# A change to a kernel

A Trainium2 kernel in raw Bass. Each change is traced through the code before it is run; then its result is given, and at the end why.

## The inputs

From the reference program:

~~~python
D_MODEL = 1024
BATCH = 1
SEQ = 512
DEPTH = 2
DEC_BATCH = 8
DEC_SEQ = 8
PAST_LEN = 1024
PAGE_SIZE = 128
HEAD_DIM = 64
N_HEADS_FOX = D_MODEL // (2 * HEAD_DIM)
N_HEADS_DIFF = D_MODEL // (4 * HEAD_DIM)
DIFF_VDIM = 2 * HEAD_DIM
FOX_WIDTH = N_HEADS_FOX * HEAD_DIM
DIFF_QK_WIDTH = N_HEADS_DIFF * 2 * HEAD_DIM
DIFF_V_WIDTH = N_HEADS_DIFF * DIFF_VDIM
L0_KV_WIDTH = FOX_WIDTH + DIFF_QK_WIDTH
N_HEADS_DSA = D_MODEL // HEAD_DIM
N_KV_DSA = N_HEADS_DSA // 4
IDX_HEADS = 4
IDX_DIM = 64
TOPK_MAX = 256
D_FF = ((8 * D_MODEL + 3 * 256 - 1) // (3 * 256)) * 256
ROPE_THETA = 10000.0
Q_BLOCK = 128
LAMBDA_INIT = 0.8 - 0.6 * math.exp(-0.3 * 0)
FORGET_BIAS_CENTER = 2.0
EPS = 1e-6
L0_WIDTHS = (FOX_WIDTH, FOX_WIDTH, FOX_WIDTH, N_HEADS_FOX, DIFF_QK_WIDTH, DIFF_QK_WIDTH, DIFF_V_WIDTH)
L1_WIDTHS = (N_HEADS_DSA * HEAD_DIM, N_KV_DSA * HEAD_DIM, N_KV_DSA * HEAD_DIM, IDX_HEADS * IDX_DIM, IDX_DIM, IDX_HEADS)
kernel_name = 'hybrid_fox_diff_dsa_step'
~~~

The reference program's inputs, by name, type and shape:

~~~text
x_prompt: float32 [1, 512, 1024]
x_sample: float32 [8, 8, 1024]
cache_l0_k: float32 [80, 128, 1024]
cache_l0_v: float32 [80, 128, 1024]
cache_l0_logf: float32 [80, 128, 8]
cache_l1_k: float32 [80, 128, 4, 64]
cache_l1_v: float32 [80, 128, 4, 64]
cache_l1_kidx: float32 [80, 128, 64]
page_table: int32 [8, 8]
attn_norm0: float32 [1024]
w_in0: float32 [1024, 3080]
b_f0: float32 [8]
qn_fox0: float32 [64]
kn_fox0: float32 [64]
qn_diff0: float32 [64]
kn_diff0: float32 [64]
lam_q1_0: float32 [64]
lam_k1_0: float32 [64]
lam_q2_0: float32 [64]
lam_k2_0: float32 [64]
subln0: float32 [128]
w_out0: float32 [1024, 1024]
ffn_norm0: float32 [1024]
w_gate0: float32 [1024, 2816]
w_up0: float32 [1024, 2816]
w_down0: float32 [2816, 1024]
attn_norm1: float32 [1024]
w_in1: float32 [1024, 1860]
qn_dsa1: float32 [64]
kn_dsa1: float32 [64]
w_out1: float32 [1024, 1024]
ffn_norm1: float32 [1024]
w_gate1: float32 [1024, 2816]
w_up1: float32 [1024, 2816]
w_down1: float32 [2816, 1024]
~~~

## The kernel

This version passes the check below. Parts that the changes do not touch are left out, as marked.

~~~python
from contextlib import ExitStack
import math
import numpy as np
import concourse.bass as bass
from concourse import mybir
P = 128
D_MODEL, SEQ, DEC_BATCH, DEC_SEQ = 1024, 512, 8, 8
PAST_LEN, PAGE_SIZE, HEAD_DIM = 1024, 128, 64
N_PAGES = PAST_LEN // PAGE_SIZE
SAMP = DEC_BATCH * DEC_SEQ
TOK = SEQ + SAMP
WIDE = TOK + SAMP
PT = SEQ // P
NT = PT + 1
KC = D_MODEL // P
D_FF = ((8 * D_MODEL + 3 * 256 - 1) // (3 * 256)) * 256
FC = D_FF // P
HALF = HEAD_DIM // 2
FOX = D_MODEL // (2 * HEAD_DIM)
# ... lines 20 to 23 left out
KEYS = PAST_LEN + DEC_SEQ
BANK = 512
# ... lines 26 to 33 left out
AX = mybir.AxisListType.X
# ... lines 35 to 38 left out
ds = bass.ds
# ... lines 40 to 42 left out
    shape = list(ap.shape)
# ... lines 44 to 46 left out
    cols, at = [], {}
# ... lines 48 to 51 left out
        at[name] = (sum(c.shape[1] for c in cols), a.shape[1])
# ... lines 53 to 82 left out
class Steps:
    def __init__(self, eng, sem, before=0):
        self.eng, self.sem, self.before, self.n = eng, sem, before, 0
    def ok(self, ins):
        self.n += 1
        return ins.then_inc(self.sem, 1)
    def wait(self):
        self.eng.wait_ge(self.sem, self.before + self.n)
# ... lines 91 to 95 left out
        self.K, self.tiles, self.issued, self.counts, self.landed = K, [], 0, [0, 0], []
# ... lines 97 to 134 left out
    def ready(self, eng, n, more=0):
# ... lines 136 to 164 left out
        self.nc, self.K, self.gain, self.rows_ready, self.banks = nc, K, gain, rows_ready, banks
        names = ("squared", "mean_ok", "rstd_ok", "scaled", "turned", "out_act", "out_dve", "gain_in")
        self.S = {x: K.sem(f"{tag}_{x}") for x in names}
        sb = lambda name, shape: mem.enter_context(nc.sbuf_tensor(f"{tag}_{name}", shape, F32))
# ... lines 169 to 226 left out
        for u, src, hi, _, _ in self.pieces(t):
# ... lines 228 to 230 left out
        for u, src, hi, lo, below in self.pieces(t):
# ... lines 232 to 237 left out
    rows_in = [K.sem(f"rows_landed_{t}") for t in range(NT)]
    const, small = K.sem("const_landed"), K.sem("small_landed")
# ... lines 240 to 253 left out
        block = mem.enter_context(nc.Block())
# ... lines 255 to 270 left out
        def _(act):
            for t in range(NT):
                norm.square_of(act, t)
            norm.out_hi(act, 0)
            norm.out_hi(act, 1)
            W.hi(act, 0)
            for t in range(2, NT):
                norm.out_hi(act, t)
        @block.gpsimd
        def _(pool):
            pool.wait_ge(const, 16)
            for t in range(NT):
                norm.root_of(pool, t)
# ... lines 284 to 295 left out
            dve.tensor_copy(K.ident_bf[:, :], K.c("ident"))
# ... lines 297 to 299 left out
        def _(pe):
            pe.wait_ge(const, 16)
            for t in range(NT):
                norm.turn(pe, t)
# ... lines 304 to 318 left out
def project(nc, K, parts, tag, side=None):
    names = ("multiplied", "squared", "mean_ok", "rstd_ok", "gained", "psum_free", "roped", "scaled", "turned",
             "tables", "turned_out", "copied", "chain", "copies_stored", "passed", "lower_out", "whole")
    S = {n: K.sem(f"{tag}_{n}") for n in names}
# ... lines 323 to 360 left out
        for n, _ in p.tiles[:-1]:
# ... lines 362 to 366 left out
        for n, _ in p.tiles[:-1] if t == 0 else p.tiles[-1:] if t == NT - 1 else ():
# ... lines 368 to 376 left out
    with ExitStack() as mem:
        sb = lambda name, shape: mem.enter_context(nc.sbuf_tensor(f"{tag}_{name}", shape, F32))
# ... lines 379 to 398 left out
        block = mem.enter_context(nc.Block())
# ... lines 400 to 405 left out
        def _(sp):
            tiles = [n for p in parts for n, _ in p.tiles]
            for i, n in enumerate(tiles):
                W.load_up_to(sp, n + 2)
                if gates is not None:
                    gates.sync(sp, i)
            if gates is not None:
                gates.end_sync(sp)
# ... lines 414 to 539 left out
        def _(dve):
            s = Steps(dve, S["chain"])
# ... lines 542 to 603 left out
            def rotate(i, src):
# ... lines 605 to 621 left out
                if p.heads == 5 * HEAD_DIM:
                    for e in range(2):
                        at, other = (p.heads - HEAD_DIM + x * HALF for x in (e, 1 - e))
# ... lines 625 to 664 left out
class ForgetGates:
    CUTS = (0, 2 * P, TOK)
    def __init__(self, nc, K, mem, rows):
        self.nc, self.K, self.rows = nc, K, rows
# ... lines 669 to 671 left out
        self.S = {n: K.sem("gates_" + n) for n in names}
        self.S["pages_in"] = nc.alloc_semaphore(name="gates_pages_in")
        sb = lambda name, shape, dt=F32: mem.enter_context(nc.sbuf_tensor("gates_" + name, shape, dt))
        self.w_hi, self.w_lo = sb("w_hi", [P, KC, FOX], F32R), sb("w_lo", [P, KC, FOX], F32R)
        self.low, self.e = sb("low", [P, NT, FOX]), sb("e", [P, NT, FOX])
        pages = sb("pages", [P, PAGE_SIZE * FOX])
# ... lines 678 to 684 left out
        bank = K.ps[:, 5, :]
# ... lines 686 to 691 left out
    def tensor(self, pe, slot):
        K, S = self.K, self.S
# ... lines 694 to 704 left out
        if slot == 4:
            pe.wait_ge(S["copied"], 2)
            for t in range(NT):
                n, half = rows_of(t), int(t * P >= self.CUTS[1])
                at = t * P - self.CUTS[half]
# ... lines 710 to 728 left out
        K, S = self.K, self.S
# ... lines 730 to 745 left out
        K = self.K
# ... lines 747 to 753 left out
        K, S = self.K, self.S
        s = self.chain = Steps(dve, S["chain"])
# ... lines 756 to 768 left out
        K, S, s = self.K, self.S, self.chain
# ... lines 770 to 823 left out
        K, S, scr = self.K, self.S, self.K.fox_rows
# ... lines 825 to 839 left out
def prompt_attention(nc, K, tag, q_at, k_at, v_at, gates, mask, mixed, sample_top=None, early_keys=None, retired=(), prompt_top=None):
    names = ("scored", "shifted", "exped", "summed", "scaled", "blended", "turned_0", "turned_1", "out_0", "out_1",
             "weighed", "read_out", "finished", "chain")
    S = {n: K.sem(f"{tag}_{n}") for n in names}
# ... lines 844 to 849 left out
    with ExitStack() as mem:
        sb = lambda name, shape: mem.enter_context(nc.sbuf_tensor(f"{tag}_{name}", shape, F32))
        probs = sb("probs", [P, 3, 2, SEQ])
        probs_t = sb("probs_t", [P, 3, 2, SEQ])
        minus, total, scale = (sb(x, [P, 2 * n]) for x in ("minus", "total", "scale"))
        block = mem.enter_context(nc.Block())
        O, R = K.ps[:, 6, :], K.ps[:, 7, :]
# ... lines 857 to 861 left out
        def _(pe):
            def scores(u):
# ... lines 864 to 892 left out
            def weigh(u):
# ... lines 894 to 923 left out
        def _(act):
            def exps(u):
# ... lines 926 to 930 left out
                for i in range(2):
                    act.activation(keys_of(u, i), K.ps[:, 2 * (u % 2) + i, 0:width(u)], ACT.Exp,
                                   bias=minus[:, 2 * u + i:2 * u + i + 1],
                                   accum_out=total[:, 2 * u + i:2 * u + i + 1]).then_inc(S["exped"], 1)
# ... lines 935 to 943 left out
            def finish(u):
                p, qt = units[u]
                if qt == PT - 1:
                    act.wait_ge(S["weighed"], u + 1)
                    act.activation(K.att[:, p, 0:SEQ], O, ACT.Copy)\
                       .then_inc(S["finished"] if mixed(p) else S["read_out"], 1)
# ... lines 950 to 958 left out
            def _(pool):
                for lo, hi in number_runs(retired):
                    pool.sem_clear(range(lo, hi))
                for u, (p, _) in enumerate(units):
                    if mixed(p):
                        pool.wait_ge(S["exped"], 2 * u + 1)
                        pool.wait_ge(S["summed"], u + 1)
                        pool.tensor_scalar(keys_of(u, 0), keys_of(u, 0), scale[:, 2 * u:2 * u + 1], None, ALU.mult)\
                            .then_inc(S["scaled"], 1)
        @block.vector
        def _(dve):
            s = Steps(dve, S["chain"])
# ... lines 971 to 978 left out
            def sums(u):
                dve.wait_ge(S["exped"], 2 * u + 2)
                dve.reciprocal(scale[:, 2 * u:2 * u + 2], total[:, 2 * u:2 * u + 2]).then_inc(S["summed"], 1)
                if mixed(units[u][0]):
                    dve.wait_ge(S["summed"], u + 1)
                    s.ok(dve.tensor_scalar(scale[:, 2 * u + 1:2 * u + 2], scale[:, 2 * u + 1:2 * u + 2],
                                           K.minus_lam[:, 0:1], None, ALU.mult))
# ... lines 986 to 991 left out
            def finish(u):
                p, qt = units[u]
                if not mixed(p) and qt == PT - 1:
                    dve.wait_ge(S["read_out"], n_plain[u + 1] // PT)
                    dve.wait_ge(S["weighed"], u + 1)
                    dve.tensor_tensor(K.att[:, p, 0:SEQ], K.att[:, p, 0:SEQ], R, ALU.mult).then_inc(S["finished"], 1)
# ... lines 998 to 1010 left out
        def _(sp):
            if early_keys is not None:
                early_keys.load(sp)
            if sample_top is not None:
                sample_top.store(sp)
class EarlyKeys:
    def __init__(self, K, tag, cache_k, first_at):
        self.K, self.cache_k = K, cache_k
        self.k_in = [K.sem(f"{tag}_k_in_{j}") for j in range(N_PAGES)]
# ... lines 1020 to 1022 left out
        self.pages = [(K.kt0[:, :], raw)[j // 4][:, (j % 4) * width:(j % 4 + 1) * width] if first_at is None else
                      raw[:, first_at + j * width:first_at + (j + 1) * width] for j in range(N_PAGES)]
# ... lines 1025 to 1031 left out
        self.K, self.views, self.squares, self.banks = K, views, squares, banks
        names = ("squared", "summed", "mean_ok", "rstd_ok", "spread", "normed")
        self.S = {x: K.sem(f"{name}_{x}") for x in names}
        self.n = len(views)
        self.per = squares[0].shape[1] // P
        self.sums = sums[:, 0:self.n * self.per]
# ... lines 1038 to 1081 left out
def sample_attention(nc, K, tag, cache_k, cache_v, new_v, row_bias, bias_sel, width, chunks, fill_q, new_k, new_mask,
                     coef, out, early=None):
# ... lines 1084 to 1086 left out
    S = {n: K.sem(f"{tag}_{n}") for n in names}
    k_in = [K.sem(f"{tag}_k_in_{j}") for j in range(N_PAGES)] if early is None else early.k_in
    v_in = [K.sem(f"{tag}_v_in_{j}") for j in range(N_PAGES)]
# ... lines 1090 to 1093 left out
    rows4 = [slice(32 * i, 32 * i + 32) for i in range(4)]
    group_chunks = [(2 * i, 2 * i + 1) if chunks == KC else (i // 2,) for i in range(4)]
    vw = width // 4
    with ExitStack() as mem:
        sb = lambda name, shape: mem.enter_context(nc.sbuf_tensor(f"{tag}_{name}", shape, F32))
        kslot = sb("kslot", [P, N_PAGES, width])
        vslot = sb("vslot", [P, N_PAGES, width])
        kt = [half.rearrange("p (c n) -> p c n", n=BANK)[:, 0:chunks, :] for half in (K.kt0[:, :], K.w_raw.rearrange("p a n -> p (a n)"))]
        qz = sb("qz", [P, chunks, P])
        vnew = sb("vnew", [DEC_SEQ, width])
        bias = mem.enter_context(nc.sbuf_tensor(f"{tag}_bias", [DEC_SEQ, KEYS], bias_sel.dtype))
        knew = sb("knew", [P, chunks, DEC_SEQ])
        snew = sb("snew", [P, DEC_SEQ])
        probs = sb("probs", [P, KEYS])
        pt = sb("pt", [P, N_PAGES, P])
        ptn = sb("ptn", [DEC_SEQ, P])
        st = sb("st", [P, 10])
        o_sb = sb("o_sb", [P, max(vw, P)])
# ... lines 1112 to 1121 left out
        block = mem.enter_context(nc.Block())
        SC, NEWS, NEWT, O = K.ps[:, 2:4, :], K.ps[:, 4, 0:DEC_SEQ], K.ps[0:DEC_SEQ, 4, P:2 * P], K.ps[:, 7, 0:vw]
        OT = K.ps[:, 4, 2 * P:4 * P].rearrange("p (x n) -> p x n", x=2)
# ... lines 1125 to 1130 left out
        def _(sp):
# ... lines 1132 to 1134 left out
            def load_k(b, ids, pages_of):
                for j in pages_of:
                    i = [n for n, (pages, _) in enumerate(units) if j in pages][-1]
                    sp.wait_ge(S["turned_dve"] if i % 2 else S["turned_act"], b * half_units + i // 2 + 1)
                    sp.dma_start(kslot[:, j, :], cache_k[ds(ids[j], 1), :, :].rearrange("a k d -> (a k) d"))\
                      .then_inc(k_in[j], 16)
# ... lines 1141 to 1143 left out
            def load_v(b, ids, pages_of):
                if pages_of[0] == 0:
                    sp.wait_ge(S["weighed"], b + 1)
                    sp.dma_start(vnew[:, :], new_v(b)).then_inc(S["new_v_in"], 16)
                    if is_first(b) and early.kt_elsewhere:
                        sp.wait_ge(S["scored"], 4)
                for j in pages_of:
                    sp.dma_start(vslot[:, j, :], cache_v[ds(ids[j], 1), :, :].rearrange("a k d -> (a k) d"))\
                      .then_inc(v_in[j], 16)
            ids = page_ids(0)
# ... lines 1154 to 1156 left out
            for b in range(LAST):
# ... lines 1158 to 1163 left out
                ids = next_ids
            load_v(LAST, ids, range(N_PAGES))
        @block.tensor
        def _(pe):
            def turn_k(b, which):
                for i in which:
                    pages, cs = units[i]
                    for j in pages:
                        pe.wait_ge(k_in[j], b * 16 + 16)
                    pe.wait_ge(S["kt_dve"] if i % 2 else S["kt_act"], b * half_units + i // 2 + 1)
                    for x, (j, c) in enumerate((j, c) for c in cs for j in pages):
                        page = early.pages[j] if is_first(b) else kslot[:, j, :]
                        ins = pe.transpose(K.ps[:, i % 2, x * P:(x + 1) * P], page[:, c * P:(c + 1) * P], K.c("ident"))
                    ins.then_inc(S["turned_dve"] if i % 2 else S["turned_act"], 1)
            def score_groups(dst, bias_row, keys_at):
                pe.matmul(dst, bias_sel, bias_row, start=True, stop=True)
                for x in range(len(group_chunks[0])):
                    for i in range(4):
                        c = group_chunks[i][x]
                        ins = pe.matmul(dst[rows4[i], :], qz[:, c, rows4[i]], keys_at(c), start=False,
                                        stop=True, skip_group_check=True)
                ins.then_inc(S["scored"], 1)
            def scores(b):
                pe.wait_ge(S["q_ok"], b + 1)
                pe.wait_ge(S["bias_in"], b * 16 + 16)
                for g in range(2):
                    pe.wait_ge(S["kt_act"], (b * 2 + g + 1) * (half_units // 2) + 1)
                    pe.wait_ge(S["kt_dve"], (b * 2 + g + 1) * (half_units // 2) + 1)
                    if g == 1:
                        pe.wait_ge(S["o_read"], b + 1)
                    score_groups(SC[:, g, :], bias[:, g * BANK:(g + 1) * BANK], lambda c: (kt_first if is_first(b) else kt)[g][:, c, :])
                score_groups(NEWS, bias[:, PAST_LEN:KEYS], lambda c: knew[:, c, :])
            def turn_probs(b):
                for g in range(2):
                    pe.wait_ge(S["exped"], b * 3 + (1, 3)[g])
                    for j in range(4):
                        ins = pe.transpose(K.ps[:, 5 + g, j * P:(j + 1) * P],
                                           probs[:, (4 * g + j) * P:(4 * g + j + 1) * P], K.c("ident"))
                    if g == 1:
                        ins = pe.transpose(NEWT, probs[:, PAST_LEN:KEYS], K.c("ident"))
                    ins.then_inc(S["pt_turned"], 1)
            def weigh(b):
                pe.wait_ge(S["new_v_in"], b * 16 + 16)
                pe.wait_ge(S["o_copied"], b + 1)
                pe.wait_ge(S["pt_act"], b + 1)
                pe.wait_ge(S["pt_dve"], b + 1)
                for j in range(N_PAGES):
                    pe.wait_ge(v_in[j], b * 16 + 16)
# ... lines 1212 to 1217 left out
                ins.then_inc(S["weighed"], 1)
            def turn_o(b):
                pe.wait_ge(S["o_copied"], b + 2)
                for x in range(0, vw, P):
                    ins = pe.transpose(OT[:, x // P, :], o_sb[:, x:x + P], K.c("ident"))
                ins.then_inc(S["o_turned"], 1)
            pe.sem_inc(S["turned_act"], half_units)
            pe.sem_inc(S["turned_dve"], half_units)
            pe.sem_inc(S["weighed"], 1)
            pe.sem_inc(S["scored"], 1)
            pe.sem_inc(S["o_read"], 1)
# ... lines 1229 to 1248 left out
        def kt_out(eng, i, b):
            pages, cs = units[i]
            g = pages[0] // 4
            eng.wait_ge(S["turned_dve"] if i % 2 else S["turned_act"], (b + 1) * half_units + i // 2 + 1)
            j0 = pages[0] % 4
            dst = (kt_first if is_first(b) else kt)[g][:, cs[0]:cs[-1] + 1, j0 * P:(j0 + len(pages)) * P]
            src = K.ps[:, i % 2, :].rearrange("p (c n) -> p c n", c=len(cs))
            if i % 2:
                eng.tensor_copy(dst, src).then_inc(S["kt_dve"], 1)
            else:
                eng.activation(dst, src, ACT.Copy).then_inc(S["kt_act"], 1)
        @block.scalar
        def _(act):
            if subln is not None:
                subln.square(act)
            act.sem_inc(S["kt_act"], 1)
# ... lines 1265 to 1268 left out
            def exps(b):
                act.wait_ge(S["shifted"], b + 1)
                for x, (c0, c1, src) in enumerate(((0, BANK, SC[:, 0, :]), (BANK, PAST_LEN, SC[:, 1, :]),
                                                   (PAST_LEN, KEYS, snew[:, :]))):
                    act.activation(probs[:, c0:c1], src, ACT.Exp, bias=st[:, 3:4], accum_out=st[:, 4 + x:5 + x])\
                       .then_inc(S["exped"], 1)
            def probs_out(b):
                act.wait_ge(S["pt_turned"], b * 2 + 1)
                act.activation(pt[:, 0:4, :], K.ps[:, 5, :].rearrange("p (j n) -> p j n", j=4), ACT.Copy)\
                   .then_inc(S["pt_act"], 1)
            keys(0, range(len(units)))
            with act.Fori(0, LAST) as b:
                act.wait_ge(S["scored"], b * 3 + 4)
# ... lines 1282 to 1290 left out
        def _(pool):
            if subln is not None:
                subln.root(pool)
        @block.vector
        def _(dve):
            s0 = Steps(dve, S["chain"])
            s0.ok(dve.memset(qz[:, :, :], 0.0))
            dve.memset(o_sb[:, :], 0.0)
            s0.wait()
            dve.sem_inc(S["kt_dve"], 1)
            dve.sem_inc(S["o_copied"], 1)
            STEPS = 7 + (0 if coef is None else 1)
            def queries(b):
                dve.tensor_copy(knew[:, :, :], new_k[:, :, ds(b * DEC_SEQ, DEC_SEQ)])
                fill_q(dve, qz, b, S["q_ok"])
# ... lines 1306 to 1309 left out
            def shift(b, s):
                for g in range(2):
                    dve.wait_ge(S["scored"], b * 3 + 2 + g)
                    s.ok(dve.tensor_reduce(st[:, g:g + 1], SC[:, g, :], AX, ALU.max))
                dve.wait_ge(S["scored"], b * 3 + 4)
                if new_mask is None:
                    s.ok(dve.tensor_copy(snew[:, :], NEWS))
                else:
                    s.ok(dve.tensor_tensor(snew[:, :], NEWS, new_mask, ALU.add))
                s.wait()
                s.ok(dve.tensor_reduce(st[:, 2:3], snew[:, :], AX, ALU.max))
                s.wait()
                dve.tensor_reduce(st[:, 3:4], st[:, 0:3], AX, ALU.max, negate=True).then_inc(S["shifted"], 1)
            def weights(b, s):
                dve.wait_ge(S["exped"], b * 3 + 3)
                s.ok(dve.tensor_reduce(st[:, 7:8], st[:, 4:7], AX, ALU.add))
                s.wait()
                s.ok(dve.reciprocal(st[:, 8:9], st[:, 7:8]))
                s.wait()
                if coef is not None:
                    s.ok(dve.tensor_scalar(st[:, 9:10], st[:, 8:9], coef, None, ALU.mult))
                    s.wait()
            def probs_out(b, s):
                dve.wait_ge(S["pt_turned"], b * 2 + 2)
                s.ok(dve.tensor_copy(ptn[:, :], NEWT))
                assert s.n == STEPS
                dve.tensor_copy(pt[:, 4:8, :], K.ps[:, 6, :].rearrange("p (j n) -> p j n", j=4))\
                   .then_inc(S["pt_dve"], 1)
                s.wait()
            def o_out(b):
                dve.wait_ge(S["weighed"], b + 2)
                dve.tensor_scalar(o_sb[:, 0:vw], O, st[:, 8:9] if coef is None else st[:, 9:10], None, ALU.mult)\
                   .then_inc(S["o_copied"], 1)
            def finish(b):
                dve.wait_ge(S["o_turned"], b + 1)
                out(dve, OT, b).then_inc(S["o_read"], 1)
            queries(0)
            keys(0, range(half_units))
            if subln is not None:
                subln.mean(dve)
            keys(0, range(half_units, len(units)))
            if subln is not None:
                subln.apply(dve)
            with dve.Fori(0, LAST) as b:
                s = Steps(dve, S["chain"], b * STEPS + 1)
                shift(b, s)
                keys(b + 1, stretch[0][:4])
                weights(b, s)
                keys(b + 1, stretch[0][4:])
                probs_out(b, s)
                queries(b + 1)
                keys(b + 1, stretch[1])
                o_out(b)
                keys(b + 1, stretch[2])
                finish(b)
                keys(b + 1, stretch[3])
            s = Steps(dve, S["chain"], LAST * STEPS + 1)
            shift(LAST, s)
            weights(LAST, s)
# ... lines 1369 to 1374 stand in the diff
    hi_ok, lo_ok = (K.sem(f"{tag}_{x}") for x in ("hi_ok", "lo_ok")) if split else (None, None)
    late, last_tile = W.take_late(), tiles[-1][-1][0]
    W.leave(last_tile + 2)
    n_passed = 0
    for half in range(2):
        for tile, _ in tiles[half][:-1]:
            n_passed += 1
            W.used[tile] = (passed, n_passed)
        W.used[tiles[half][-1][0]] = (multiplied, NT * (half + 1))
    def rows_ready(eng, t):
        eng.wait_ge(added, NT + t + 1)
    with ExitStack() as mem:
        norm = None if gain is None else NormToFeatures(nc, K, mem, gain, tag + "n", rows_ready, (2, 3, 4))
        heads = None
        if subln:
            square = mem.enter_context(nc.sbuf_tensor(f"{tag}_square", [P, DIFF * SAMP], F32))
            heads = HeadNorm(K, f"{tag}_heads", [K.att[:, 4:8, SEQ:TOK]], [square[:, :]], K.ps[:, 7, :],
                             [K.ps[:, 6, :]])
        block = mem.enter_context(nc.Block())
        @block.sync
        def _(sp):
            if norm is not None:
                norm.load_gain(sp)
            W.load_up_to(sp, last_tile + 3)
            if store is not None:
                for t in range(NT):
                    rows_ready(sp, t)
                    store(sp, t)
        @block.tensor
        def _(pe):
            for half in range(2):
                first, last = tiles[half][0][1][0], tiles[half][-1][1][-1]
                for tile, chunks in tiles[half]:
                    W.ready(pe, tile)
                    hi, lo = (x[:, 0:len(chunks) * BANK].rearrange("p (k n) -> p k n", n=BANK)
# ... lines 1410 to 1436 left out
        def _(act):
            if heads is not None:
                heads.square(act)
            if split:
                for c in range(KC):
                    act.activation(K.feat_hi[:, c, 0:SEQ], K.att[:, c, 0:SEQ], ACT.Copy).then_inc(hi_ok, 1)
                if heads is not None:
                    heads.done(act)
                act.activation(K.feat_hi[:, :, SEQ:TOK], K.att[:, :, SEQ:TOK], ACT.Copy).then_inc(hi_ok, 1)
# ... lines 1446 to 1458 left out
        def _(pool):
            if heads is not None:
                heads.root(pool)
            if norm is not None:
                for t in range(NT):
                    norm.root_of(pool, t)
        @block.vector
        def _(dve):
# ... lines 1467 to 1481 left out
            def add(item):
# ... lines 1483 to 1485 left out
                if t == PT:
                    dve.tensor_tensor(dst, dst, K.ps[0:SAMP, item % 8, :], ALU.add).then_inc(upper, 1)
                    dve.wait_ge(upper, half + 1)
                    dve.tensor_tensor(dst, dst, K.ps[SAMP:2 * SAMP, item % 8, :], ALU.add).then_inc(added, 1)
                else:
                    dve.tensor_tensor(dst, dst, K.ps[:, item % 8, :], ALU.add).then_inc(added, 1)
# ... lines 1492 to 1511 left out
def gate_up(nc, K, tag, act_hi, act_lo, first, n_chunks, pages=None):
    S = {n: K.sem(f"{tag}_{n}") for n in ("multiplied", "silu_ok", "up_ok", "hi_ok", "chunk_ok")}
# ... lines 1514 to 1521 left out
    with ExitStack() as mem:
        silu = mem.enter_context(nc.sbuf_tensor(f"{tag}_silu", [P, 2, 2, H], F32))
        prod = mem.enter_context(nc.sbuf_tensor(f"{tag}_prod", [P, 2, 2, H], F32))
        block = mem.enter_context(nc.Block())
# ... lines 1526 to 1531 left out
        def at(buf, n, stride, first, count):
# ... lines 1533 to 1537 left out
        def _(sp):
            if pages is not None:
                total = DEC_BATCH * N_PAGES
                for n in range(n_chunks):
                    W.load_up_to(sp, first + n + 2)
                    pages.load(sp, total * n // n_chunks, total * (n + 1) // n_chunks)
            W.load_up_to(sp, first + n_chunks + 2)
# ... lines 1545 to 1561 left out
        def _(act):
            def step(n, x, i):
# ... lines 1564 to 1572 left out
                act.activation(at(act_hi, n, WIDE, 0, TOK), flat(x), ACT.Copy).then_inc(S["hi_ok"], 1)
# ... lines 1574 to 1601 left out
class SampleTop:
    HALVES = 2 * (K_SAMPLE // 8)
    def __init__(self, nc, K, mem):
        self.K = K
        self.scores = mem.enter_context(nc.sbuf_tensor("sample_scores", [SAMP, KEYS], F32))
# ... lines 1607 to 1624 left out
        self.K = K
# ... lines 1626 to 1628 left out
        K = self.K
# ... lines 1630 to 1633 left out
class PromptTop:
    ROUNDS = K_PROMPT // 8
    WITH_SCORES = 5
    def __init__(self, nc, K, mem):
        self.K = K
        self.prompt = mem.enter_context(nc.sbuf_tensor("select_prompt", [P, 3, SEQ], F32))
        self.best = mem.enter_context(nc.sbuf_tensor("select_best", [P, 3, 8], F32))
        self.views = [self.prompt[:, qt - 1, 0:(qt + 1) * P] for qt in range(1, PT)]
        self.chain, self.mask_ok = K.sem("select_chain"), K.sem("select_mask_ok")
# ... lines 1643 to 1647 left out
        for _ in range(count):
# ... lines 1649 to 1664 left out
    def masks(self, dve):
        K = self.K
# ... lines 1667 to 1672 left out
def score_keys(nc, K, top, sample_top, kidx_pages):
    names = ("kidx_turned", "kt_ok", "p_scored", "p_relu", "p_ok", "s_scored", "s_relu", "s_mixed", "chain",
             "weights_in", "weights_out", "q_ok", "mix_ok")
    S = {n: K.sem("scores_" + n) for n in names}
    GROUP = 4
    with ExitStack() as mem:
        sb = lambda name, shape: mem.enter_context(nc.sbuf_tensor("scores_" + name, shape, F32))
        relu = sb("relu", [P, 4, SEQ])
        kt = sb("kt", [P, DEC_BATCH, 4, P])
# ... lines 1682 to 1685 left out
        block = mem.enter_context(nc.Block())
        p_units = [(qt, h) for qt in range(1, PT) for h in range(IDXH)]
        U = len(p_units)
        NEWS, NEWO = K.ps[:, 0, 0:DEC_SEQ], K.ps[0:32, 3, 0:DEC_SEQ]
        @block.sync
        def _(sp):
            sp.dma_start(K.idx_weights, K.wi[0:SAMP, PT, :]).then_inc(S["weights_out"], 16)
            sp.wait_ge(S["weights_out"], 16)
            by = K.idx_weights.rearrange("(g b q) h -> b h q g", g=2, b=GROUP)
            with nc.allow_non_contiguous_dma(reason="256 words"):
                for b in range(GROUP):
                    for h in range(IDXH):
                        at = 32 * b + DEC_SEQ * h
                        sp.dma_start(wt[at:at + DEC_SEQ, :], by[b, h]).then_inc(S["weights_in"], 16)
        @block.tensor
        def _(pe):
# ... lines 1702 to 1715 left out
            def scores(g):
# ... lines 1717 to 1773 left out
        def _(dve):
            s = Steps(dve, S["chain"])
            for half in range(2):
                for par in range(2):
                    src = K.qi[par * HEAD_DIM:(par + 1) * HEAD_DIM, :, SEQ:TOK].rearrange(
# ... lines 1779 to 1782 left out
            dve.sem_inc(S["q_ok"], 1)
            for u, (qt, h) in enumerate(p_units):
                w = (qt + 1) * P
                dst, src, wh = top.prompt[:, qt - 1, 0:w], relu[:, u % 4, 0:w], K.wi[:, qt, h:h + 1]
                dve.wait_ge(S["p_relu"], u + 1)
                if h == 0:
                    dve.tensor_scalar(dst, src, wh, None, ALU.mult).then_inc(S["p_ok"], 1)
# ... lines 1790 to 1795 left out
            for qt in range(1, PT):
                at = top.prompt[:, qt - 1, qt * P:(qt + 1) * P]
# ... lines 1798 to 1802 left out
            def rows(g):
                dve.wait_ge(S["s_mixed"], g + 1)
                now = slice(32 * g, 32 * g + 32)
# ... lines 1806 to 1811 left out
            s.wait()
            top.s.wait()
class Results:
    def __init__(self, K):
        self.K, self.done = K, K.sem("results_stored")
    def store(self, sp, t):
        K = self.K
        dst = K.y_prompt[0, t * P:(t + 1) * P, :] if t < PT else K.y_sample.rearrange("b t d -> (b t) d")
# ... lines 1820 to 1822 left out
def two_layers(nc, K):
# ... lines 1824 to 1844 left out
    def tok_rows(prompt, sample, c0, c1):
        def at(t):
# ... lines 1847 to 1864 left out
    with ExitStack() as layer:
        sb = lambda mem, name, shape: mem.enter_context(nc.sbuf_tensor(name, shape, F32))
        qs, ks = sb(layer, "qs0", [P, KC, SAMP]), sb(layer, "ks0", [P, KC, SAMP])
        K.logf = sb(layer, "logf", [P, NT, FOX])
        with ExitStack() as pr:
# ... lines 1870 to 1897 left out
            early = EarlyKeys(K, "s0", K.cache_l0_k, None)
# ... lines 1899 to 1904 left out
        def fill_q0(dve, qz, b, ok):
# ... lines 1906 to 1911 left out
            ins.then_inc(ok, 1)
        def out0_fn(dve, OT, b):
            now = ds(b * DEC_SEQ + SEQ, DEC_SEQ)
# ... lines 1915 to 1930 left out
    with second as layer:
        sb = lambda mem, name, shape: mem.enter_context(nc.sbuf_tensor(name, shape, F32))
        qs, ks = sb(layer, "qs1", [P, KC, SAMP]), sb(layer, "ks1", [P, 2, SAMP])
        vs = sb(layer, "vs1", [SAMP, 256])
        with ExitStack() as pr:
# ... lines 1936 to 1942 left out
            parts = [Part(l1["idx"], 324, 320, None, True,
# ... lines 1944 to 1947 left out
                          copies=[(slice(320, 324), lambda t: K.wi[0:rows_of(t), t, :], None, None,
                                   lambda dve, dst, src, s: dve.tensor_scalar(dst, src, SCALE * IDXH ** -0.5, None,
                                                                              ALU.mult))]),
                     Part(l1["kv"], 512, 256, 5, True,
                          stores=[(slice(0, 256), tok_rows(K.p_l1_k, K.s_l1_k, 0, 256))],
                          turns=[(plain(j), to(kp, ks, j), 1.0) for j in range(2)],
                          copies=[(slice(256, 512), lambda t: vp[:, t, :] if t < PT else vs[:, :],
                                   tok_rows(K.p_l1_v, K.s_l1_v, 0, 256), tok_rows(K.p_l1_v, K.s_l1_v, 0, 256), None)])]
# ... lines 1956 to 1959 left out
            project(nc, K, parts[:1], "pi")
            score_keys(nc, K, top, sample_top, kidx_pages)
            project(nc, K, parts[1:], "p1", side=top)
            early = EarlyKeys(K, "s1", K.cache_l1_k.rearrange("n k g d -> n k (g d)"), 2 * BANK)
            prompt_attention(
                nc, K, "a1", q_at=lambda p, i, qt: qp[half_rows(i), p, qt * P:(qt + 1) * P],
                k_at=lambda p, i: kp[half_rows(i), p // 4, :],
                v_at=lambda p, i, j: vp[:, j, (p // 4 * 2 + i) * HEAD_DIM:(p // 4 * 2 + i + 1) * HEAD_DIM],
                gates=False, mask=K.mask, mixed=lambda p: False, sample_top=sample_top, prompt_top=top, early_keys=early)
        def fill_q1(dve, qz, b, ok):
            for half in range(2):
                rows = slice(half * HEAD_DIM, (half + 1) * HEAD_DIM)
                for g in range(2):
                    col = (8 * g + 4 * half) * DEC_SEQ
                    dst = qz[rows, g, col:col + 4 * DEC_SEQ].rearrange("p (r q) -> p r q", r=4)
                    ins = dve.tensor_copy(dst, qs[rows, 4 * g:4 * g + 4, ds(b * DEC_SEQ, DEC_SEQ)])
            ins.then_inc(ok, 1)
        def out1_fn(dve, OT, b):
            o = OT[0:HEAD_DIM, 0, :].rearrange("p (g a r q) -> p g a r q", g=2, a=2, r=4)
            now = ds(b * DEC_SEQ + SEQ, DEC_SEQ)
            for half in range(2):
# ... lines 1981 to 1991 stand in the diff
    runs = []
    for n in sorted(h.num for h in sems):
        if runs and runs[-1][1] == n:
            runs[-1][1] = n + 1
        else:
            runs.append([n, n + 1])
    return runs
def renew_semaphores(nc, K):
    runs = number_runs(K.phase_sems)
    with nc.Block() as block:
        @block.gpsimd
        def _(pool):
            for lo, hi in runs:
                pool.sem_clear(range(lo, hi))
    for h in K.phase_sems:
        nc.release_semaphore(h)
    K.phase_sems = []
def build(nc, ins, outs, const_in):
    with ExitStack() as ctx:
        sb = lambda name, shape, dt=F32: ctx.enter_context(nc.sbuf_tensor(name, shape, dt))
        K = Kernel()
        K.x_prompt, K.x_sample, K.cache_l0_k = ins["x_prompt"], ins["x_sample"], ins["cache_l0_k"]
        K.cache_l0_v, K.cache_l0_logf, K.cache_l1_k = ins["cache_l0_v"], ins["cache_l0_logf"], ins["cache_l1_k"]
        K.cache_l1_v, K.cache_l1_kidx, K.page_table = ins["cache_l1_v"], ins["cache_l1_kidx"], ins["page_table"]
        K.b_f0, K.subln0, K.w_in0 = ins["b_f0"], ins["subln0"], ins["w_in0"]
        K.w_out0, K.w_gate0, K.w_up0 = ins["w_out0"], ins["w_gate0"], ins["w_up0"]
        K.w_down0, K.w_in1, K.w_out1 = ins["w_down0"], ins["w_in1"], ins["w_out1"]
        K.w_gate1, K.w_up1, K.w_down1 = ins["w_gate1"], ins["w_up1"], ins["w_down1"]
        flat = lambda x: x.rearrange("b t d -> (b t) d")
        heads_flat = lambda x: x.rearrange("b t g d -> (b t) (g d)")
        K.y_prompt, K.y_sample = outs["y_prompt"], outs["y_sample"]
        K.p_l0_k, K.p_l0_v, K.p_l0_logf = flat(outs["p_l0_k"]), flat(outs["p_l0_v"]), flat(outs["p_l0_logf"])
        K.p_l1_kidx, K.s_l0_k, K.s_l0_v = flat(outs["p_l1_kidx"]), flat(outs["s_l0_k"]), flat(outs["s_l0_v"])
        K.s_l0_logf, K.s_l1_kidx = flat(outs["s_l0_logf"]), flat(outs["s_l1_kidx"])
        K.p_l1_k, K.p_l1_v, K.s_l1_k = heads_flat(outs["p_l1_k"]), heads_flat(outs["p_l1_v"]), heads_flat(outs["s_l1_k"])
        K.s_l1_v = heads_flat(outs["s_l1_v"])
        K.phase_sems = []
        def sem(name):
            handle = nc.alloc_semaphore(name=name)
            K.phase_sems.append(handle)
            return handle
        K.sem = sem
        K.const_in = const_in
        K.head_gains = [ins[n] for n in ("qn_fox0", "kn_fox0", "qn_diff0", "kn_diff0", "qn_dsa1", "kn_dsa1")]
        K.norm_gains = [ins[n] for n in ("attn_norm0", "ffn_norm0", "attn_norm1", "ffn_norm1")]
        K.lam_vecs = [ins[n] for n in ("lam_q1_0", "lam_k1_0", "lam_q2_0", "lam_k2_0")]
        scratch = lambda name, shape: nc.dram_tensor(name, shape, F32, kind="Internal").ap()
        K.fox_rows = scratch("fox_rows", (DEC_BATCH, FOX, KEYS))
        K.mask_rows = nc.dram_tensor("mask_rows", (DEC_BATCH, DEC_SEQ, KEYS), BF16, kind="Internal").ap()
        K.idx_weights = scratch("idx_weights", (SAMP, IDXH))
        K.ps = ctx.enter_context(nc.psum_tensor("ps", [P, 8, BANK], F32))
        K.resid = sb("resid", [P, NT, D_MODEL])
        feat_hi_at = nc.sbuf_base
        K.feat_hi = sb("feat_hi", [P, KC, WIDE], F32R)
        feat_lo_at = nc.sbuf_base
        K.feat_lo = sb("feat_lo", [P, KC, TOK], F32R)
        K.att = nc.alloc_sbuf_tensor_at("att", [P, KC, TOK], F32, offset=feat_lo_at)
        K.mask = nc.alloc_sbuf_tensor_at("mask", [P, PT, SEQ], BF16, offset=feat_hi_at)
        K.sample_mask = nc.alloc_sbuf_tensor_at("sample_mask", [SAMP, KEYS], BF16, offset=feat_hi_at + 4 * SEQ * 2)
        K.query_bf = nc.alloc_sbuf_tensor_at("query_bf", [DEC_SEQ, P], BF16, offset=feat_hi_at + 16 * SEQ * 2)
        K.kt0 = nc.alloc_sbuf_tensor_at("kt0", [P, 2 * Weights.SIZE], F32, offset=feat_hi_at)
# ... lines 2053 to 2094 left out
~~~

## The check

Each version is built for the chip and then run in the instruction-level simulator with its race detector on. The run must end, and the outputs must be finite and agree with the reference within bounds. A version can fail by a data race, a semaphore race, a deadlock, NaN or inf, wrong values, a read of memory that it has not written, or a refusal by the build. The simulator fills memory that was never written with NaN and refuses most reads of bytes that still belong to an earlier tile. The race detector takes semaphore waits and drains, with what follows from them, as order. Queue order serves between TensorE's matmuls and transposes, except in the row-tile case below; on another engine it does not order a compute instruction's write after an earlier compute instruction's read, whatever the distance. It also counts as data races, when nothing orders them, two engines on one PSUM bank and 32-partition quadrant, reads included; two matmuls from different row tiles of one tiling mode into one bank and quadrant; and two Pool instructions in which different Q7 cores both read or both write the same 16 partitions, the cores being counted from each operand's start partition. A wait on an engine's compute instruction covers its earlier compute instructions. Most reads of SBUF or PSUM bytes last written under another tensor's name are refused, padding included.

## Change 1, to the kernel above

~~~diff
--- before.py
+++ after.py
@@ -1369,6 +1369,266 @@
             probs_out(LAST, s)
             o_out(LAST)
             finish(LAST)
+def selected_attention(nc, K, cache_k, cache_v, new_v, fill_q, new_k, out, early):
+    names = ("rows_in", "q_ok", "k_turned", "kt_act", "kt_dve", "scored", "shifted", "exped", "sum_ok", "pt_turned",
+             "pt_act", "pt_dve", "weighed", "o_copied", "o_turned", "o_read", "chain", "zeroed", "news_read",
+             "ptn_ok")
+    S = {n: K.sem("s1_" + n) for n in names}
+    k_in = [early.k_in, [K.sem(f"s1_k_in_1_{j}") for j in range(N_PAGES)]]
+    v_in = [[K.sem(f"s1_v_in_{s}_{h}") for h in range(2)] for s in range(2)]
+    WIDTH, CHUNKS, UNITS = 256, 2, N_PAGES // 2
+    VW = WIDTH // 4
+    rows4 = [slice(32 * i, 32 * i + 32) for i in range(4)]
+    with ExitStack() as mem:
+        sb = lambda name, shape, dt=F32: mem.enter_context(nc.sbuf_tensor(f"s1_{name}", shape, dt))
+        kslot, vslot = (sb(x, [P, 2, N_PAGES, WIDTH]) for x in ("kslot", "vslot"))
+        kt = K.kt0[:, 0:2 * 2 * CHUNKS * BANK].rearrange("p (s g c n) -> p s g c n", s=2, g=2, c=CHUNKS)
+        qz, knew = sb("qz", [P, 2, CHUNKS, P]), sb("knew", [P, 2, CHUNKS, DEC_SEQ])
+        vnew = sb("vnew", [DEC_SEQ, DEC_BATCH, WIDTH])
+        masks = sb("masks", [DEC_SEQ, DEC_BATCH, KEYS], BF16)
+        snew, st = sb("snew", [P, 2, DEC_SEQ]), sb("st", [P, 2, 9])
+        probs, pt, ptn = sb("probs", [P, KEYS]), sb("pt", [P, N_PAGES, P]), sb("ptn", [DEC_SEQ, P])
+        o_sb = sb("o_sb", [P, VW])
+        block = mem.enter_context(nc.Block())
+        small = K.ps[:, 7, :]
+        O, NEWT = small[:, 0:VW], small[0:DEC_SEQ, P:2 * P]
+        OT = small[:, 2 * P:3 * P].rearrange("p (x n) -> p x n", x=1)
+        B = DEC_BATCH
+        def scores_of(b):
+            return K.ps[:, 2 + 2 * (b % 2):4 + 2 * (b % 2), :]
+        def news_of(b):
+            at = VW + DEC_SEQ * (b % 2)
+            return small[:, at:at + DEC_SEQ]
+        def page_of(b, j):
+            return early.pages[j] if b == 0 else kslot[:, b % 2, j, :]
+        @block.sync
+        def _(sp):
+            def ids(b):
+                return [sp.value_load(K.pages[0:1, n:n + 1], min_val=0, max_val=cache_k.shape[0] - 1)
+                        for n in range(b * N_PAGES, (b + 1) * N_PAGES)]
+            def load_k(b, pages):
+                for j in range(N_PAGES):
+                    if b >= 2:
+                        sp.wait_ge(S["k_turned"], UNITS * (b - 2) + j // 2 + 1)
+                    sp.dma_start(kslot[:, b % 2, j, :], cache_k[ds(pages[j], 1), :, :].rearrange("a k d -> (a k) d"))\
+                      .then_inc(k_in[b % 2][j], 16)
+            def load_v(b, pages):
+                if b >= 2:
+                    sp.wait_ge(S["weighed"], b - 1)
+                for j in range(N_PAGES):
+                    sp.dma_start(vslot[:, b % 2, j, :], cache_v[ds(pages[j], 1), :, :].rearrange("a k d -> (a k) d"))\
+                      .then_inc(v_in[b % 2][j // 4], 16)
+            sp.dma_start(masks[:, :, :], K.mask_rows.rearrange("b q k -> q b k")).then_inc(S["rows_in"], 16)
+            sp.dma_start(vnew[:, :, :], new_v.rearrange("(b q) d -> q b d", b=B)).then_inc(S["rows_in"], 16)
+            now = ids(1)
+            load_k(1, now)
+            load_v(0, ids(0))
+            load_v(1, now)
+            for b in range(2, B):
+                now = ids(b)
+                load_k(b, now)
+                load_v(b, now)
+        @block.tensor
+        def _(pe):
+            def turn_k(b, i):
+                u = UNITS * b + i
+                for j in (2 * i, 2 * i + 1):
+                    pe.wait_ge(k_in[b % 2][j], 16 * (b // 2 + 1))
+                if u >= 2:
+                    pe.wait_ge(S["kt_dve"] if i % 2 else S["kt_act"], u // 2)
+                for x, (c, j) in enumerate((c, j) for c in range(CHUNKS) for j in (2 * i, 2 * i + 1)):
+                    ins = pe.transpose(K.ps[:, i % 2, x * P:(x + 1) * P], page_of(b, j)[:, c * P:(c + 1) * P], K.c("ident"))
+                ins.then_inc(S["k_turned"], 1)
+            def score_groups(b, dst, mask_row, keys_at):
+                pe.matmul(dst, K.query_bf[:, :], mask_row, start=True, stop=True)
+                for i in range(4):
+                    ins = pe.matmul(dst[rows4[i], :], qz[:, b % 2, i // 2, rows4[i]], keys_at(i // 2), start=False,
+                                    stop=True, skip_group_check=True)
+                ins.then_inc(S["scored"], 1)
+            def scores(b):
+                pe.wait_ge(S["q_ok"], b + 1)
+                if b == 0:
+                    pe.wait_ge(S["rows_in"], 32)
+                if b >= 2:
+                    pe.wait_ge(S["exped"], 3 * (b - 1))
+                for g in range(2):
+                    pe.wait_ge(S["kt_act"], 2 * b + g + 1)
+                    pe.wait_ge(S["kt_dve"], 2 * b + g + 1)
+                    score_groups(b, scores_of(b)[:, g, :], masks[:, b, g * BANK:(g + 1) * BANK], lambda c: kt[:, b % 2, g, c, :])
+                if b >= 2:
+                    pe.wait_ge(S["o_copied"], b - 1)
+                score_groups(b, news_of(b), masks[:, b, PAST_LEN:KEYS], lambda c: knew[:, b % 2, c, :])
+            def turn_probs(b, g):
+                pe.wait_ge(S["exped"], 3 * b + (1, 3)[g])
+                if g == 1:
+                    pe.wait_ge(S["pt_act"], b + 1)
+                    if b:
+                        pe.wait_ge(S["o_read"], b)
+                    elif B > 1:
+                        pe.wait_ge(S["news_read"], 2)
+                elif b:
+                    pe.wait_ge(S["pt_dve"], b)
+                for j in range(4):
+                    ins = pe.transpose(K.ps[:, 6, j * P:(j + 1) * P], probs[:, (4 * g + j) * P:(4 * g + j + 1) * P],
+                                       K.c("ident"))
+                if g == 1:
+                    ins = pe.transpose(NEWT, probs[:, PAST_LEN:KEYS], K.c("ident"))
+                ins.then_inc(S["pt_turned"], 1)
+            def weigh(b):
+                if b:
+                    pe.wait_ge(S["o_copied"], b)
+                pe.wait_ge(S["pt_act"], b + 1)
+                pe.wait_ge(S["ptn_ok"], b + 1)
+                for j in range(N_PAGES):
+                    if j % 4 == 0:
+                        pe.wait_ge(v_in[b % 2][j // 4], 64 * (b // 2 + 1))
+                    if j == 4:
+                        pe.wait_ge(S["pt_dve"], b + 1)
+                    for i in range(4):
+                        pe.matmul(O[rows4[i], :], pt[:, j, rows4[i]], vslot[:, b % 2, j, i * VW:(i + 1) * VW],
+                                  start=(j == 0), stop=False)
+                for i in range(4):
+                    ins = pe.matmul(O[rows4[i], :], ptn[:, rows4[i]], vnew[:, b, i * VW:(i + 1) * VW],
+                                    start=False, stop=True)
+                ins.then_inc(S["weighed"], 1)
+            def turn_o(b):
+                pe.wait_ge(S["o_copied"], b + 1)
+                if b:
+                    pe.wait_ge(S["o_read"], b)
+                if b + 2 < B:
+                    pe.wait_ge(S["news_read"], b + 3)
+                pe.transpose(OT[0:VW, 0, :], o_sb[:, :], K.c("ident")).then_inc(S["o_turned"], 1)
+            for i in range(UNITS):
+                turn_k(0, i)
+            scores(0)
+            for i in range(UNITS):
+                turn_k(1, i)
+            for b in range(B):
+                if b + 1 < B:
+                    scores(b + 1)
+                if b + 2 < B:
+                    turn_k(b + 2, 0)
+                    turn_k(b + 2, 1)
+                turn_probs(b, 0)
+                if b:
+                    turn_o(b - 1)
+                if b + 2 < B:
+                    turn_k(b + 2, 2)
+                turn_probs(b, 1)
+                if b + 2 < B:
+                    turn_k(b + 2, 3)
+                weigh(b)
+            turn_o(B - 1)
+        def kt_out(eng, b, i):
+            u = UNITS * b + i
+            eng.wait_ge(S["k_turned"], u + 1)
+            if b >= 2:
+                eng.wait_ge(S["scored"], 3 * (b - 1))
+            dst = kt[:, b % 2, i // 2, :, (i % 2) * 2 * P:(i % 2 + 1) * 2 * P]
+            src = K.ps[:, i % 2, :].rearrange("p (c n) -> p c n", c=CHUNKS)
+            if i % 2:
+                eng.tensor_copy(dst, src).then_inc(S["kt_dve"], 1)
+            else:
+                eng.activation(dst, src, ACT.Copy).then_inc(S["kt_act"], 1)
+        @block.scalar
+        def _(act):
+            def exp(b, x):
+                if x == 0:
+                    act.wait_ge(S["shifted"], b + 1)
+                    if b >= 2:
+                        act.wait_ge(S["sum_ok"], b - 1)
+                if b:
+                    act.wait_ge(S["pt_turned"], 2 * b - (x == 0))
+                c0, c1, src = ((0, BANK, scores_of(b)[:, 0, :]), (BANK, PAST_LEN, scores_of(b)[:, 1, :]),
+                               (PAST_LEN, KEYS, snew[:, b % 2, :]))[x]
+                act.activation(probs[:, c0:c1], src, ACT.Exp, bias=st[:, b % 2, 3:4],
+                               accum_out=st[:, b % 2, 4 + x:5 + x]).then_inc(S["exped"], 1)
+            def probs_out(b):
+                act.wait_ge(S["pt_turned"], 2 * b + 1)
+                if b:
+                    act.wait_ge(S["weighed"], b)
+                act.activation(pt[:, 0:4, :], K.ps[:, 6, :].rearrange("p (j n) -> p j n", j=4), ACT.Copy)\
+                   .then_inc(S["pt_act"], 1)
+            for b in range(2):
+                kt_out(act, b, 0)
+                kt_out(act, b, 2)
+            for x in range(3):
+                exp(0, x)
+            for b in range(B):
+                if b + 2 < B:
+                    kt_out(act, b + 2, 0)
+                probs_out(b)
+                if b + 1 < B:
+                    exp(b + 1, 0)
+                if b + 2 < B:
+                    kt_out(act, b + 2, 2)
+                if b + 1 < B:
+                    exp(b + 1, 1)
+                    exp(b + 1, 2)
+        @block.vector
+        def _(dve):
+            s = Steps(dve, S["chain"])
+            def queries(b):
+                if b >= 2:
+                    dve.wait_ge(S["scored"], 3 * (b - 1))
+                dve.tensor_copy(knew[:, b % 2, :, :], new_k[:, :, b * DEC_SEQ:(b + 1) * DEC_SEQ])
+                fill_q(dve, qz[:, b % 2, :, :], b, S["q_ok"])
+            def shift(b):
+                at = st[:, b % 2, :]
+                for g in range(2):
+                    dve.wait_ge(S["scored"], 3 * b + 1 + g)
+                    s.ok(dve.tensor_reduce(at[:, g:g + 1], scores_of(b)[:, g, :], AX, ALU.max))
+                dve.wait_ge(S["scored"], 3 * b + 3)
+                dve.tensor_copy(snew[:, b % 2, :], news_of(b)).then_inc(S["news_read"], 1)
+                dve.wait_ge(S["news_read"], b + 1)
+                s.ok(dve.tensor_reduce(at[:, 2:3], snew[:, b % 2, :], AX, ALU.max))
+                s.wait()
+                dve.tensor_reduce(at[:, 3:4], at[:, 0:3], AX, ALU.max, negate=True).then_inc(S["shifted"], 1)
+            def sums(b):
+                at = st[:, b % 2, :]
+                dve.wait_ge(S["exped"], 3 * b + 3)
+                s.ok(dve.tensor_reduce(at[:, 7:8], at[:, 4:7], AX, ALU.add))
+                s.wait()
+                dve.reciprocal(at[:, 8:9], at[:, 7:8]).then_inc(S["sum_ok"], 1)
+            def probs_out(b):
+                dve.wait_ge(S["pt_turned"], 2 * b + 2)
+                if b:
+                    dve.wait_ge(S["weighed"], b)
+                dve.tensor_copy(ptn[:, :], NEWT).then_inc(S["ptn_ok"], 1)
+                dve.tensor_copy(pt[:, 4:8, :], K.ps[:, 6, :].rearrange("p (j n) -> p j n", j=4)).then_inc(S["pt_dve"], 1)
+            def o_out(b):
+                dve.wait_ge(S["weighed"], b + 1)
+                dve.wait_ge(S["sum_ok"], b + 1)
+                if b:
+                    dve.wait_ge(S["o_turned"], b)
+                dve.tensor_scalar(o_sb[:, :], O, st[:, b % 2, 8:9], None, ALU.mult).then_inc(S["o_copied"], 1)
+            def finish(b):
+                dve.wait_ge(S["o_turned"], b + 1)
+                out(dve, OT, b).then_inc(S["o_read"], 1)
+            dve.memset(qz[:, :, :, :], 0.0).then_inc(S["zeroed"], 1)
+            dve.wait_ge(S["zeroed"], 1)
+            queries(0)
+            kt_out(dve, 0, 1)
+            kt_out(dve, 0, 3)
+            queries(1)
+            shift(0)
+            kt_out(dve, 1, 1)
+            kt_out(dve, 1, 3)
+            for b in range(B):
+                sums(b)
+                if b + 1 < B:
+                    shift(b + 1)
+                if b + 2 < B:
+                    kt_out(dve, b + 2, 1)
+                if b:
+                    finish(b - 1)
+                if b + 2 < B:
+                    queries(b + 2)
+                probs_out(b)
+                if b + 2 < B:
+                    kt_out(dve, b + 2, 3)
+                o_out(b)
+            finish(B - 1)
 def add_product(nc, K, tag, lhs_at, tiles, split=False, gain=None, store=None, subln=False):
     W = K.weights
     multiplied, added, passed, upper = (K.sem(f"{tag}_{x}") for x in ("multiplied", "added", "passed", "upper_added"))
@@ -1981,11 +2241,9 @@
                 ins = dve.tensor_copy(K.att[half * HEAD_DIM:(half + 1) * HEAD_DIM, :, now]
                                       .rearrange("p (g r) q -> p g r q", g=2), o[:, :, half, :, :])
             return ins
-        sample_attention(
-            nc, K, "s1", K.cache_l1_k.rearrange("n k g d -> n k (g d)"), K.cache_l1_v.rearrange("n k g d -> n k (g d)"),
-            lambda b: K.s_l1_v[ds(b * DEC_SEQ, DEC_SEQ), :],
-            lambda b: K.mask_rows[ds(b, 1), :, :].rearrange("a q k -> (a q) k"), K.query_bf[:, :], 256, 2, fill_q1,
-            ks, None, None, out1_fn, early)
+        selected_attention(
+            nc, K, K.cache_l1_k.rearrange("n k g d -> n k (g d)"), K.cache_l1_v.rearrange("n k g d -> n k (g d)"),
+            K.s_l1_v, fill_q1, ks, out1_fn, early)
     add_product(nc, K, "o1", lambda c, t: feat_lhs(K, c, t), out1, split=True, gain=3)
     ffn("f1", ffn1, store=Results(K).store)
 def number_runs(sems):
~~~

### Trace

1. The diff, hunk by hunk.
   - Hunk 1 adds `selected_attention`: unrolled over 8 sequences, with two-slot `kslot`, `vslot`, `qz`, `knew`, `snew` and `st`, and single `probs`, `pt`, `ptn`, `o_sb`. Transposed keys sit in `K.kt0[:, 0:4096]`. PSUM: banks 0-1 key transposes, 2-5 scores, 6 probability transposes, 7 for O, news, NEWT and OT. About 20 named semaphores plus `k_in` and `v_in`.
   - Hunk 2 replaces the layer-1 `sample_attention` call, dropping its `Fori` loops and its pre-increments.

2. Space. Bytes per partition: kslot 16384, vslot 16384, qz 2048, knew 128, vnew 8192, masks 16512, snew 64, st 72, probs 4128, pt 4096, ptn 512, o_sb 256, about 68.8 KB. The layer-0 `sample_attention` uses width 1024, so kslot and vslot alone take 65536, and qz, vnew, probs and pt add 16 KB. The printed layer-0 tensors outside it are no smaller than layer 1's printed ones. Space closes.

3. Does `kt` overwrite `query_bf`? 4096 fp32 cover bytes 0..16384 from `feat_hi_at`; `query_bf` starts at `16 * SEQ * 2` = 16384. They touch without overlap. `kt` does now cover `sample_mask` (4096..6160), which a 1024-float view did not. Its store is issued in the prompt attention block. The old call received no handle to that store, yet read `K.mask_rows`, as this one does, so completion must be settled before the call; the body of `store` is left out. Early pages lie in `raw`, from 1024 on, under their own name.

4. Loads. `k_in[0]` is `early.k_in`: 16 for b=0, 32 for b=2; the wait `16 * (b // 2 + 1)` gives 16, 32. `load_k(2)` page j waits `k_turned` 0+j//2+1, the transpose that read sequence 0's early page j. `v_in` sums four DMAs: 64, then 128, and `load_v(b)` waits `weighed` b-1, which is `weigh(b-2)`. The Trainium skill warns about partial counts when DMAs share a semaphore; only full totals are awaited here, and no later-round DMA is in flight before the total was consumed. `rows_in` 32 is likewise a full total.

5. Banks 0-1. Unit u waits `u // 2` copies of its parity: u=8 waits `kt_act` 4, that is (0,0),(0,2),(1,0),(1,2). Bank 0 is read only by ACT, bank 1 only by DVE. `kt_out(b)` waits `scored` 3(b-1), all of `scores(b-2)`, before rewriting the slot. `scores` waits 2b+g+1 copies on both engines, matching units 2g and 2g+1. Columns: x is c outer, page inner, matching `(c n)` with n=256.

6. Bank 7 is the sharpest question: the Trainium skill says PE, DVE and ACT must be kept apart by bank and quadrant, not by address. Can PE write one piece while DVE reads another?
   - news(1) against the read of news(0): `scores(1)` first waits `kt_dve` 3, which is `kt_out(dve, 1, 1)`, after `shift(0)` on DVE. Closed.
   - NEWT(0): waits `news_read` 2, so news(1) has been read.
   - `weigh(0)`: waits `ptn_ok` 1, after the NEWT read.
   - news(2): waits `o_copied` 1, after O(0) was read.
   - `turn_o(0)`: waits `news_read` 3, after news(2) was read.
   - NEWT(1): waits `o_read` 1, after OT(0) was read. Then the cycle repeats.
   - Middle, b=4: news(5) waits `o_copied` 4, `turn_o(3)` waits `news_read` 6, NEWT(4) waits `o_read` 4.
   - End: `turn_o(6)` has no news wait, but `o_copied` 7 follows `shift(7)` on DVE; `turn_o(7)` waits `o_copied` 8 and `o_read` 7.
   ACT never touches bank 7.

7. Written bits in bank 7. A news start clears the whole bank's bits, but no O group is open then: PE issues `weigh` whole, and matmuls complete in order. O's four groups open in different quadrants, and j=0 starts each once. Column ranges 0:64, 64:80, 128:256 and 256:384 are disjoint.

8. Bank 6: `turn_probs(b,0)` waits `pt_dve` b, `turn_probs(b,1)` waits `pt_act` b+1. Banks 2-5: `scores(b)` waits `exped` 3(b-1), all exps of b-2. DVE's reductions precede `shifted`, ACT's reads follow it. No shared moment.

9. SBUF reuse, including DVE against itself.
   - `probs`: `exp(b,0)` waits `pt_turned` 2b-1, the g=0 transposes of b-1; x=1,2 wait 2b.
   - `pt`, `ptn`: both writers wait `weighed` b. PE reads pages 4..7 after `pt_dve`.
   - `st` columns 4..6: ACT waits `sum_ok` b-1. Column 3 is rewritten in `shift(b)`, after `sums(b-2)` waited ACT's exps. Is column 8 rewritten while `o_out(b-2)` still reads it? `sums(b)` waits exps behind `scored` 3b+3, and news(b) waited `o_copied` b-1. Ordered.
   - Columns 0..2: the reduce of b-2 precedes `shifted`, exps and the `exped` wait. Column 7: `sum_ok` awaited in `o_out`.
   - `o_sb`: `o_turned` b. `qz`, `knew`: `scored` 3(b-1); the memset is awaited by `zeroed`.
   - RAW in `shift`: the `news_read` wait and `s.wait()` stand before each dependent reduce, and `sums` waits before its reciprocal.

10. Deadlock, by hand. Start: early pages feed `turn_k(0)`; DVE copies (0,1) and (0,3), then `shift(0)`; PE's unit u=7 needs `kt_dve` 3, copied after `shift(0)`, whose scores are already issued. Trip 0: NEWT waits `shift(1)`, behind `sums(0)`, whose exps ACT issued in its prologue.
    Middle trip b: `scores(b+1)` needs (b+1,3) from DVE trip b-1; `turn_o(b-1)` needs `shift(b+1)`, which needs only `sums(b)` and scores already issued. `turn_k(b+2,2)` needs ACT's first copy of trip b, which precedes `probs_out(b)`. `turn_k(b+2,3)` needs DVE's (b+2,1), before `finish(b-1)`. SP's `load_k(b+2)` sits behind `load_v(b+1)`, which needs `weigh(b-1)`, finished before PE's trip b. The last trips drop the guarded calls on all engines alike. No cycle.

11. Operands. `o_sb` [128,64] transposes to `OT[0:64, 0, :]`, the part `out1_fn` reads. `masks` and `query_bf` are both bf16 with 8 partitions. PSUM reads go to DVE and ACT only; the DMAs touch SBUF and DRAM. `value_load` makes 64 ids on SP, 16 live at once at the start; how registers are reused is not traced here, and the setting of `K.pages` is left out.

12. Weighing. No count fails in the traced trips. The riskiest access is PE writing bank 7 beside DVE's reads; `pe.wait_ge(S["news_read"], b + 3)` with the `o_copied`, `o_read` and `ptn_ok` waits closes it. The remaining doubt lies in untraced register handling and the unprinted mask store. The forecast is a pass.

Verdict before the run: it passes the check (chance of passing: 83 in 100).

### Result

The version passed the check. It also gave the right result on a Trainium2 chip.

## Why change 1 passed

A near version failed with a data race:

~~~text
PsumBankConflict: PSUM bank conflict (core 0): PE WRITE(ps) and the earlier DVE READ(ps) both use PSUM bank 7, partitions 0-31, and nothing orders them: the earlier instruction is DVE instruction #1284 and engine PE is only synchronized with DVE instructions through #1279.
Prior Instruction I-14604 : DVE TensorCopy wait:S[s1_scored]>=6 out=[dt.float32@s1_snew_set+8:[[16, 128], [1, 8]]] in=[dt.float32@ps_set+3656:[[4096, 128], [1, 8]]]  update:S[s1_chain]++1
[cut]
~~~

From that version to this one:

~~~diff
--- before.py
+++ after.py
@@ -1372,5 +1372,6 @@
 def selected_attention(nc, K, cache_k, cache_v, new_v, fill_q, new_k, out, early):
     names = ("rows_in", "q_ok", "k_turned", "kt_act", "kt_dve", "scored", "shifted", "exped", "sum_ok", "pt_turned",
-             "pt_act", "pt_dve", "weighed", "o_copied", "o_turned", "o_read", "chain", "zeroed")
+             "pt_act", "pt_dve", "weighed", "o_copied", "o_turned", "o_read", "chain", "zeroed", "news_read",
+             "ptn_ok")
     S = {n: K.sem("s1_" + n) for n in names}
     k_in = [early.k_in, [K.sem(f"s1_k_in_1_{j}") for j in range(N_PAGES)]]
@@ -1455,4 +1456,6 @@
                     pe.wait_ge(S["kt_dve"], 2 * b + g + 1)
                     score_groups(b, scores_of(b)[:, g, :], masks[:, b, g * BANK:(g + 1) * BANK], lambda c: kt[:, b % 2, g, c, :])
+                if b >= 2:
+                    pe.wait_ge(S["o_copied"], b - 1)
                 score_groups(b, news_of(b), masks[:, b, PAST_LEN:KEYS], lambda c: knew[:, b % 2, c, :])
             def turn_probs(b, g):
@@ -1460,4 +1463,8 @@
                 if g == 1:
                     pe.wait_ge(S["pt_act"], b + 1)
+                    if b:
+                        pe.wait_ge(S["o_read"], b)
+                    elif B > 1:
+                        pe.wait_ge(S["news_read"], 2)
                 elif b:
                     pe.wait_ge(S["pt_dve"], b)
@@ -1472,4 +1479,5 @@
                     pe.wait_ge(S["o_copied"], b)
                 pe.wait_ge(S["pt_act"], b + 1)
+                pe.wait_ge(S["ptn_ok"], b + 1)
                 for j in range(N_PAGES):
                     if j % 4 == 0:
@@ -1488,4 +1496,6 @@
                 if b:
                     pe.wait_ge(S["o_read"], b)
+                if b + 2 < B:
+                    pe.wait_ge(S["news_read"], b + 3)
                 pe.transpose(OT[0:VW, 0, :], o_sb[:, :], K.c("ident")).then_inc(S["o_turned"], 1)
             for i in range(UNITS):
@@ -1497,10 +1507,10 @@
                 if b + 1 < B:
                     scores(b + 1)
-                if b:
-                    turn_o(b - 1)
                 if b + 2 < B:
                     turn_k(b + 2, 0)
                     turn_k(b + 2, 1)
                 turn_probs(b, 0)
+                if b:
+                    turn_o(b - 1)
                 if b + 2 < B:
                     turn_k(b + 2, 2)
@@ -1570,6 +1580,6 @@
                     s.ok(dve.tensor_reduce(at[:, g:g + 1], scores_of(b)[:, g, :], AX, ALU.max))
                 dve.wait_ge(S["scored"], 3 * b + 3)
-                s.ok(dve.tensor_copy(snew[:, b % 2, :], news_of(b)))
-                s.wait()
+                dve.tensor_copy(snew[:, b % 2, :], news_of(b)).then_inc(S["news_read"], 1)
+                dve.wait_ge(S["news_read"], b + 1)
                 s.ok(dve.tensor_reduce(at[:, 2:3], snew[:, b % 2, :], AX, ALU.max))
                 s.wait()
@@ -1585,6 +1595,5 @@
                 if b:
                     dve.wait_ge(S["weighed"], b)
-                s.ok(dve.tensor_copy(ptn[:, :], NEWT))
-                s.wait()
+                dve.tensor_copy(ptn[:, :], NEWT).then_inc(S["ptn_ok"], 1)
                 dve.tensor_copy(pt[:, 4:8, :], K.ps[:, 6, :].rearrange("p (j n) -> p j n", j=4)).then_inc(S["pt_dve"], 1)
             def o_out(b):
@@ -1610,8 +1619,9 @@
                 if b + 1 < B:
                     shift(b + 1)
+                if b + 2 < B:
+                    kt_out(dve, b + 2, 1)
                 if b:
                     finish(b - 1)
                 if b + 2 < B:
-                    kt_out(dve, b + 2, 1)
                     queries(b + 2)
                 probs_out(b)
~~~

The easiest place to break is PSUM bank 7, where `small` holds O, both `news_of` slots, NEWT and OT: PE writes them and DVE reads them. The Trainium skill's PSUM page says two engines on one bank and quadrant collide whatever the address, so each PE write needs a wait behind the last DVE read of any piece.

In the near version the read of news went to `s1_chain`, which PE never waits on. The message names such a read: `s1_scored` >= 6 is `shift(1)`, slot `s1_snew_set+8`, unordered with a PE write to bank 7. The PE instruction is cut; likely it is NEWT in `turn_probs(0, 1)`, which followed `scores(1)` with no wait on that read.

Here the copy ends in `.then_inc(S["news_read"], 1)`, and PE waits `pe.wait_ge(S["news_read"], 2)` before NEWT(0). Later trips use `pe.wait_ge(S["news_read"], b + 3)` before OT and `pe.wait_ge(S["o_read"], b)` before NEWT. `ptn_ok` guards the NEWT read before `weigh`, and `o_copied` b-1 guards O before news. The near version's chip behaviour: not run.

The trace in hindsight. The forecast was right. Step 6 decided it: its chain news, NEWT, O, news, OT names the wait before each PE write into bank 7, with right counts (b=4: `o_copied` 4, `news_read` 6, `o_read` 4).

Step 10 is right in "`turn_k(b+2,3)` needs DVE's (b+2,1), before `finish(b-1)`": that unit is u = 4b+11, waiting `kt_dve` 2b+5, which is (b+2,1), so that holds; its "SP's `load_k(b+2)` sits behind `load_v(b+1)`, which needs `weigh(b-1)`" holds also. 

Steps 2, 3 and 11 leaned on left-out lines: layer-0 tensors, the mask store, the setting of `K.pages`. The pass settles these for the check, and the chip run gave the right result.

To carry over. When several small PSUM tiles are packed into one bank, list every PE write and every other engine's read of that bank in issue order, and find for each write a semaphore wait that covers the last read, whatever its columns.
